# A change to a kernel

A Trainium2 kernel in raw Bass. Each change is traced through the code before it is run; then its result is given, and at the end why.

## The inputs

From the reference program:

~~~python
D_MODEL = 1024
BATCH = 1
SEQ = 1024
DEPTH = 2
HEAD_DIM = 64
N_MIXERS = 4
HEADS_PER_MIXER = D_MODEL // (N_MIXERS * HEAD_DIM)
GROUP_WIDTH = HEADS_PER_MIXER * HEAD_DIM
MIX_WIDTH = N_MIXERS * GROUP_WIDTH
BLOCK = 128
NORM_EPS = 1e-6
MLA_Q_RANK = 192
MLA_KV_RANK = 128
MLA_NOPE = 32
MLA_ROPE = 32
MLA_V = HEAD_DIM
ROPE_BASE = 10000.0
DILATED_PAIRS = ((128, 1), (512, 4), (2048, 16))
DIL_ALIGN = BLOCK * 16
SWA_WINDOW = 128
SWA_KV_HEADS = 2
SWA_GROUP = HEADS_PER_MIXER // SWA_KV_HEADS
N_GROUPS = 4
EXPERTS_PER_GROUP = 8
N_EXPERTS = N_GROUPS * EXPERTS_PER_GROUP
TOP_K = 2
D_EXPERT = 256
EXPERT_BLOCK = 128
IN_SPLITS = (MLA_Q_RANK, MLA_KV_RANK, MLA_ROPE, 3 * GROUP_WIDTH, 3 * GROUP_WIDTH, HEADS_PER_MIXER, GROUP_WIDTH, 2 * SWA_KV_HEADS * HEAD_DIM)
IN_WIDTH = sum(IN_SPLITS)
kernel_name = 'hybrid_headgroup_mla_dilated_fox_swa_hmoe'
_drawn_inputs = setup_inputs
def setup_inputs(seed: int = 0) -> dict:
    key = jax.random.key(seed)
    ks = jax.random.split(key, 20)
    def nrm(k, shape, scale):
        return jax.random.normal(k, shape, jnp.float32) * scale
    def gain(k, shape):
        return 1.0 + 0.02 * jax.random.normal(k, shape, jnp.float32)
    H = HEADS_PER_MIXER
    return {
        'x': nrm(ks[0], (BATCH, SEQ, D_MODEL), 1.0),
        'norm1_g': gain(ks[1], (DEPTH, D_MODEL)),
        'w_in': nrm(ks[2], (DEPTH, D_MODEL, IN_WIDTH), D_MODEL ** -0.5),
        'mla_gcq': gain(ks[3], (DEPTH, MLA_Q_RANK)),
        'mla_gckv': gain(ks[4], (DEPTH, MLA_KV_RANK)),
        'mla_wuq': nrm(ks[5], (DEPTH, MLA_Q_RANK, H * (MLA_NOPE + MLA_ROPE)), MLA_Q_RANK ** -0.5),
        'mla_wukv': nrm(ks[6], (DEPTH, MLA_KV_RANK, H * (MLA_NOPE + MLA_V)), MLA_KV_RANK ** -0.5),
        'qk_gq': gain(ks[7], (DEPTH, N_MIXERS, HEAD_DIM)),
        'qk_gk': gain(ks[8], (DEPTH, N_MIXERS, HEAD_DIM)),
        'fox_bf': 2.0 + 0.5 * jax.random.normal(ks[9], (DEPTH, H), jnp.float32),
        'sink': nrm(ks[10], (DEPTH, H), 0.5),
        'w_o': nrm(ks[11], (DEPTH, MIX_WIDTH, D_MODEL), 0.5 * MIX_WIDTH ** -0.5),
        'norm2_g': gain(ks[12], (DEPTH, D_MODEL)),
        'w_rg': nrm(ks[13], (DEPTH, D_MODEL, N_GROUPS), D_MODEL ** -0.5),
        'b_rg': nrm(ks[14], (DEPTH, N_GROUPS), 0.01),
        'w_re': nrm(ks[15], (DEPTH, D_MODEL, N_EXPERTS), D_MODEL ** -0.5),
        'b_re': nrm(ks[16], (DEPTH, N_EXPERTS), 0.01),
        'w1': nrm(ks[17], (DEPTH, N_EXPERTS, D_MODEL, D_EXPERT), D_MODEL ** -0.5),
        'w3': nrm(ks[18], (DEPTH, N_EXPERTS, D_MODEL, D_EXPERT), D_MODEL ** -0.5),
        'w2': nrm(ks[19], (DEPTH, N_EXPERTS, D_EXPERT, D_MODEL), D_EXPERT ** -0.5),
    }
def setup_inputs(seed=0):
    import zlib
    import numpy as np
    out = dict(_drawn_inputs(seed))
    spreads = {}
    factors = {'norm1_g': 2.763,
     'mla_gcq': 6.918,
     'mla_gckv': 5.742,
     'qk_gq': 3.596,
     'qk_gk': 4.575,
     'sink': 8.0}
    for name, (base, spread) in spreads.items():
        noise = np.random.default_rng([zlib.crc32(name.encode()), seed]).standard_normal(out[name].shape)
        drawn = base * np.exp(spread * noise) if base else spread * noise
        out[name] = jnp.asarray(drawn.astype(out[name].dtype))
    for name, factor in factors.items():
        out[name] = (out[name] * factor).astype(out[name].dtype)
    return out
~~~

## The kernel

This version passes the check below. Parts that the changes do not touch are left out, as marked.

~~~python
import itertools
from contextlib import ExitStack
import concourse.bass as bass
from concourse import mybir
ALU = mybir.AluOpType
ACT = mybir.ActivationFunctionType
AX = mybir.AxisListType
F32 = mybir.dt.float32
I32 = mybir.dt.int32
U32 = mybir.dt.uint32
P = 128
EPS = 1e-6
NEG = -1e30
HD = 64
HEADS = 4
MIXERS = 4
# ... lines 17 to 25 left out
        self.sem, self.per_pass = sem, per_pass
    def at(self, done, k):
        return done * self.per_pass + k
def trunk(nc, ins, consts, scratch, out):
    x_in = ins["x"]
    _, SEQ, D = x_in.shape
    L = ins["w_o"].shape[0]
    NT = SEQ // P
    KT = D // P
# ... lines 35 to 47 left out
    with ctx:
# ... lines 49 to 58 left out
        ident, ones, upto, before = (fixed[:, n * P:(n + 1) * P] for n in range(4))
        iota = fixed[:, 4 * P:5 * P]
        after = itertools.accumulate((5 * P, NT * NROPE, 1, 2 * NT, 1, 1))
# ... lines 62 to 88 left out
        s.NT = NT
# ... lines 90 to 133 left out
        s.before = before
# ... lines 135 to 168 left out
        attend_sems = attend_signals(s)
# ... lines 170 to 176 left out
        s.attend_sems = attend_sems
# ... lines 178 to 180 left out
        for layer in range(L):
            with nc.Block() as block:
                project(nc, s, project_sems, layer, block)
                attend(nc, s, attend_sems, layer, block)
# ... lines 185 to 193 left out
def keep_busy(pe, s, bank, count, cols=512):
# ... lines 195 to 206 left out
def load_w_in(sp, s, g, layer, chunks=range(len(CHUNKS))):
# ... lines 208 to 213 left out
    NT = s.NT
# ... lines 215 to 255 left out
def load_y(sp, s, g, t):
# ... lines 257 to 259 left out
    for a, b, place in ((0, 768, outer), (768, 1024, inner)):
        sp.dma_start(place, rows[:, :, a:b]).then_inc(g.x[t % 2].sem, 16)
def project(nc, s, g, layer, block):
    P_, NT, KT = P, s.NT, s.KT
    D = s.D
    x_t = [s.r_tile[:, j * 1024:(j + 1) * 1024] for j in range(2)]
# ... lines 266 to 284 left out
    def blockfn(block):
        @block.sync
        def _(sp):
            def load_turned(t):
                sp.dma_start(uT_flat[t % 2], ins["x_turned"][t]).then_inc(g.ux[t % 2].sem, 16)
            if layer == 0:
# ... lines 291 to 293 left out
                sp.dma_start(x_t[1], s.x_f[P:2 * P]).then_inc(g.x[1].sem, 16)
# ... lines 295 to 300 left out
            for t in range(NT):
                j = t % 2
                if layer > 0:
                    sp.wait_ge(g.xa.sem, g.xa.at(layer - 1, 4 * (t + 1)))
                    sp.dma_start(s.out_f[t * P:(t + 1) * P], x_t[j]).then_inc(g.xs[j].sem, 16)
                if t + 2 < NT and layer == 0:
                    sp.wait_ge(g.x_sq.sem, g.x_sq.at(0, t + 1))
                    sp.dma_start(x_t[j], s.x_f[(t + 2) * P:(t + 3) * P]).then_inc(g.x[j].sem, 16)
                    sp.wait_ge(g.mm.sem, g.mm.at(0, 6 * (t + 1)))
                    load_turned(t + 2)
                elif t + 2 < NT:
# ... lines 312 to 316 left out
                    sp.dma_start(x_t[j], s.h_dram[(t + 2) * P:(t + 3) * P]).then_inc(g.x[j].sem, 16)
# ... lines 318 to 378 left out
        def _(act):
# ... lines 380 to 391 left out
            def tile(i, j, last):
                t = 2 * i + j
                def evac(c):
# ... lines 395 to 406 left out
                    if c == 4:
                        nc.scalar.activation(s.fg[:, t, :], bk[b][:, 384:388], ACT.Copy,
                                             scale=s.rx[:, j, 2:3]).then_inc(g.mo.sem, 1)
                    nc.scalar.activation(dst, bk[b][:, 0:(384 if c == 4 else CHUNKS[c])], ACT.Copy,
                                         scale=s.rx[:, j, 2:3]).then_inc(g.mo.sem, 1)
# ... lines 412 to 433 left out
                for n in range(3):
                    q = 64 if n == 1 else P
                    nc.scalar.activation(latT[j][0:q, n, :], bk[5][0:q, n * P:(n + 1) * P], ACT.Copy,
                                         scale=s.gain_lat[0:q, n:n + 1]).then_inc(g.lo.sem, 1)
# ... lines 438 to 451 left out
        def _(dve):
            dve.wait_ge(g.small.sem, g.small.at(layer, 16))
            nc.vector.memset(s.junk[:, 2:3], 0.0).then_inc(g.ao.sem, 1)
            def add_rows(i, j):
                t = 2 * i + j
                dve.wait_ge(g.x[j].sem, x_loads(s, layer, i))
                for n, (a, b, place) in enumerate(y_places(s, t)):
                    if n >= 2:
                        dve.wait_ge(g.xa.sem, g.xa.at(layer - 1, 4 * t + n - 1))
                    nc.vector.tensor_tensor(x_t[j][:, a:b], x_t[j][:, a:b], place, ALU.add).then_inc(g.xa.sem, 1)
# ... lines 462 to 545 left out
        def _(pool):
# ... lines 547 to 552 left out
            def scale(t, m):
                n = 8 if m < 3 else 6
                heads = pm[m][:, t, 0:HD * n].rearrange("p (h c) -> p h c", c=HD)
                nc.gpsimd.tensor_tensor(heads, heads, bcast(s.rs[:, t, 8 * m:8 * m + n].unsqueeze(2), [P, n, HD]),
                                        ALU.mult).then_inc(g.sc.sem, 1)
            def rotate(t):
# ... lines 559 to 563 left out
                x1, x2 = hv[:, :, 32:48], hv[:, :, 48:64]
# ... lines 565 to 571 left out
                nc.gpsimd.tensor_tensor(x2, rot[:, 2], rot[:, 3], ALU.add).then_inc(g.rope.sem, 1)
# ... lines 573 to 595 left out
PAIRS = MIXERS * HEADS // 2
MIXER_OF = (1, 0, 2, 3)
# ... lines 598 to 607 left out
        self.bank, self.at = bank, at
# ... lines 609 to 614 left out
        self.items, at = [], 0
# ... lines 616 to 620 left out
        self.both = any(x.nk > 512 for x in self.items)
        self.slot = i % 3
        self.groups = [(g, min(4, at - g)) for g in range(0, at, 4)]
def plan_steps(nt):
    steps = []
# ... lines 626 to 633 left out
def plan_ring(steps):
# ... lines 635 to 642 left out
    ring.append(("norm", (PAIRS - 1, 1), "a"))
# ... lines 644 to 653 left out
def heads_at(st):
    if st.pair + 1 == PAIRS:
# ... lines 656 to 659 left out
def attend_signals(s):
    sig = s.counted
    NT = s.NT
    steps = plan_steps(NT)
    ring = plan_ring(steps)
    n = len(steps)
# ... lines 666 to 669 left out
    g.lw = sig("earlier_keys_biased", sum(it.qb > 0 for st in steps if st.m == 2 for it in st.items))
# ... lines 671 to 673 left out
    g.wo = sig("w_o_loaded", 16)
    g.lg = sig("logits_done", n)
    g.mx = sig("logits_biased", sum(len(st.items) for st in steps))
    g.nf = sig("sink_floors", sum(len(st.items) for st in steps if st.window) // 2)
    g.ex = sig("weights_ready", sum(len(st.items) for st in steps))
# ... lines 679 to 684 left out
    g.rd = sig("denominators_inverted", 2 * PAIRS)
    g.dw = sig("denominators_stored", 16 * 2 * PAIRS)
    g.dr = [sig(f"denominators_spread{j}", 32 * PAIRS) for j in range(2)]
    g.cw = sig("gate_sums_stored", 16)
    g.cu = [sig(f"gate_sums_spread{h}", 16) for h in range(HEADS)]
    g.on = sig("heads_out", 2 * PAIRS)
    g.nm = sig("heads_normalised", 2 * PAIRS)
    return g
def attend(nc, s, g, layer, block):
    NT, SEQ = s.NT, s.SEQ
# ... lines 695 to 697 left out
    steps = plan_steps(NT)
    ring = plan_ring(steps)
    ring_at = {(kind, key): n for n, (kind, key, _) in enumerate(ring)}
# ... lines 701 to 706 left out
    def spread_to(n):
        if n >= 2 * PAIRS - 4:
# ... lines 709 to 730 left out
    def last_of(pair):
        return sum(st.pair <= pair for st in steps)
    def items_to(i):
        return sum(len(st.items) for st in steps[:i + 1])
    def step_of(pair, qb):
        return next(st for st in steps if st.pair == pair and qb in st.qbs)
# ... lines 737 to 740 left out
        sem = g.ra if who == "a" else g.rv
# ... lines 742 to 744 left out
    def groups_done(i, who):
        n = ring_at["w", (i, len(steps[i].groups) - 1)]
        return emptied(n, who)
    def spread_denominators(sp, pair, half):
# ... lines 749 to 753 left out
        if n >= 2:
            sp.wait_ge(g.nm.sem, g.nm.at(layer, n - 1))
# ... lines 756 to 758 left out
    def normalise(pool, pair, half):
# ... lines 760 to 763 left out
        nc.gpsimd.tensor_tensor(mine, mine, spread_to(n).rearrange("p (t n) -> p t n", n=P),
                                ALU.mult).then_inc(g.nm.sem, 1)
    s.spread_denominators, s.normalise = spread_denominators, normalise
    @block.sync
    def _(sp):
# ... lines 769 to 776 left out
        for st in steps:
# ... lines 778 to 783 left out
            if st.k == 0 and st.pair == 4:
                sp.wait_ge(g.pv.sem, g.pv.at(layer, last_of(3)))
                sp.dma_start(s.w_o, s.ins["w_o"][layer].rearrange("(k p) n -> p k n", p=P)).then_inc(g.wo.sem, 16)
# ... lines 787 to 798 left out
    def _(pe):
# ... lines 800 to 839 left out
        def logits(st):
# ... lines 841 to 847 left out
            for n, qb in enumerate(st.qbs):
# ... lines 849 to 867 left out
        def values(st):
# ... lines 869 to 873 left out
            for n, qb in enumerate(st.qbs):
# ... lines 875 to 890 left out
        for i in range(AHEAD):
            logits(steps[i])
        for st in steps:
            if st.i + AHEAD < len(steps):
                logits(steps[st.i + AHEAD])
            for n in range(len(st.groups)):
                transpose_weights(st, n)
            if st.i > 0:
                values(steps[st.i - 1])
# ... lines 900 to 907 left out
        values(steps[-1])
        turn_denominators(PAIRS - 1, 1)
    @block.gpsimd
    def _(pool):
# ... lines 912 to 918 left out
        for st in steps:
            for pair, half in norm_at(st):
                if 2 * pair + half < 2 * PAIRS - 2:
# ... lines 922 to 927 left out
    def _(act):
        act.wait_ge(gp.gq.sem, gp.gq.at(layer, 1))
        for q in (1, 3):
            a, half = q // 2, q % 2
            act.wait_ge(g.tp.sem, g.tp.at(layer, q + 1))
            nc.scalar.activation((qT, kT)[a][0][:, 512 * half:512 * half + 512], ring_bank("qk", (0, q)), ACT.Copy,
                                 scale=s.gain_qk[:, MIXERS * a + MIXER_OF[0]:MIXERS * a + MIXER_OF[0] + 1]).then_inc(
                                     g.ra.sem, 1)
        def forget_gates():
# ... lines 937 to 939 left out
            nc.scalar.activation(s.fox[:, 1], s.fox[:, 1], ACT.Exp, scale=-1.0).then_inc(g.fxa.sem, 1)
            act.wait_ge(g.fxa.sem, g.fxa.at(layer, 2))
            nc.scalar.activation(s.fox[:, 2], s.fox[:, 1], ACT.Ln, bias=s.ones[:, 0:1]).then_inc(g.fxa.sem, 1)
        def exponentials(st):
            x = st.pair % 2
            for n, it in enumerate(st.items):
# ... lines 946 to 951 left out
                nc.scalar.activation(p, p, ACT.Exp, bias=top, scale=-1.0,
# ... lines 953 to 985 left out
        for i in range(AHEAD):
            exponentials(steps[i])
        for st in steps:
            for n in range(0, len(st.groups), 2):
                weights_out(st, n)
                if n == 0 and st.i + AHEAD < len(steps):
                    exponentials(steps[st.i + AHEAD])
# ... lines 993 to 999 left out
        heads_done(PAIRS - 1, 1)
    @block.vector
    def _(dve):
# ... lines 1003 to 1009 left out
        def forget_and_max(st):
            x = st.pair % 2
            lower = [it for it in st.items if it.qb > 0]
            for it in lower:
                at, nk = 512 * it.bank, it.nk - P
                nc.vector.tensor_tensor_reduce(
                    out=weights[st.slot][:, it.at * P:it.at * P + nk],
                    in0=s.bank_pairs[it.j][:, at:at + nk], in1=cum_keys[x][it.j][:, 0:nk], scale=1.0, scalar=3e38,
                    op0=ALU.add, op1=ALU.min, accum_out=floor[:, x, it.j, it.qb:it.qb + 1]).then_inc(g.lw.sem, 1)
            if lower:
                done = sum(it.qb > 0 for sp_ in steps[:st.i + 1] if sp_.m == 2 for it in sp_.items)
                dve.wait_ge(g.lw.sem, g.lw.at(layer, done))
            for it in st.items:
                at, nk = 512 * it.bank, it.nk - P
                nc.vector.tensor_tensor_reduce(
                    out=weights[st.slot][:, it.at * P + nk:it.at * P + nk + P],
                    in0=s.bank_pairs[it.j][:, at + nk:at + nk + P], in1=cum_diag[x][it.j][:, nk:nk + P], scale=1.0,
                    scalar=floor[:, x, it.j, it.qb:it.qb + 1] if it.qb > 0 else 3e38,
                    op0=ALU.add, op1=ALU.min, accum_out=negmax[:, x, it.j, it.qb:it.qb + 1]).then_inc(g.mx.sem, 1)
        def bias_and_max(st):
# ... lines 1030 to 1039 left out
            if st.i >= 3:
                last = ring_at["w", (st.i - 3, len(steps[st.i - 3].groups) - 1)]
# ... lines 1042 to 1045 left out
            for n, it in enumerate(st.items):
                at = 512 * it.bank
                nc.vector.tensor_tensor_reduce(
                    out=weights[st.slot][:, it.at * P:(it.at + it.nb) * P],
                    in0=s.bank_pairs[it.j][:, at:at + it.nk], in1=tab(st, it), scale=1.0, scalar=3e38,
# ... lines 1051 to 1101 left out
        for i in range(AHEAD):
            bias_and_max(steps[i])
        for st in steps:
# ... lines 1105 to 1107 left out
            if st.i + AHEAD < len(steps):
                bias_and_max(steps[st.i + AHEAD])
# ... lines 1110 to 1117 left out
        invert(PAIRS - 1, 1)
# ... lines 1119 to 1130 left out
SETS = 7
# ... lines 1132 to 1136 left out
def plan_units(experts_n):
# ... lines 1138 to 1154 left out
    left_by = {r: max(n for n, u in enumerate(units) if r in u.ranks) for r in needed}
    place = {r: (c, 0) for c, r in enumerate(needed[:SETS])}
    first_loads, todo = [(c, r) for c, r in enumerate(needed[:SETS])], needed[SETS:]
    for n, u in enumerate(units):
        u.sets, u.loads = [place[r] for r in u.ranks], []
        for r in u.ranks:
            if left_by[r] == n and todo:
                c, use = place[r]
                place[todo[0]] = (c, use + 1)
# ... lines 1164 to 1167 left out
def route_signals(s):
    sig = s.counted
    NT, E = s.NT, s.E
# ... lines 1171 to 1174 left out
    g.wo = sig("output_projected", NT - 2 * SQUARES)
    g.tc = sig("weights_combined", 4)
    g.sc = sig("rows_combined", 4 * SQUARES)
    g.pp = sig("pair_products", 7 * SQUARES)
    g.fc = sig("first_products_copied", SQUARES)
    g.su = sig("pair_sums", SUMS * SQUARES)
# ... lines 1181 to 1191 left out
    g.pl = sig("place_steps", PLACE_STEPS * NT)
    g.tb = sig("slots_summed", NT)
    g.gd = sig("gate_differences", 2 * NT)
    g.ge = sig("gate_exps", 2 * NT)
# ... lines 1196 to 1240 left out
def weight_sets(s, last_layer):
    n13, n2 = s.KT * 2 * s.F, s.F // P * s.D
    n = n13 + n2
    at = s.KT * s.coff[-1] + s.KT * CHUNKS[-1] - 2 * n
# ... lines 1245 to 1248 left out
    tiles = whole(s.r_tile[:, s.NT * s.D - n:s.NT * s.D])
# ... lines 1250 to 1252 left out
    return [middle, low, split, after_w_o, beside, *((top, tiles) if last_layer else (tiles, top))]
def tiles_at_sets(s, last_layer):
    return range(s.NT if last_layer else s.F // P)
CHOICE_STEPS, PLACE_STEPS, GATE_STEPS, RANK_STEPS = 14, 6, 6, 8
SQUARES, SUMS = 3, 9
def route_experts(nc, s, g, layer):
    NT, KT, D, R, NG, E, F = s.NT, s.KT, s.D, s.R, s.NG, s.E, s.F
# ... lines 1260 to 1266 left out
    x_t = pair_of(8192, D)
    hT = [a.rearrange("p (k n) -> p k n", k=KT) for a in pair_of(10240, D)]
    squares = w[:, 21248:21248 + D]
    at = [12288]
# ... lines 1271 to 1279 left out
    both, upto_now = [take(E) for _ in range(2)], [take(E) for _ in range(2)]
# ... lines 1281 to 1298 left out
    h_t = [s.r_tile[:, t * D:(t + 1) * D] for t in range(NT)]
    mix = [a.rearrange("p (k n) -> p k n", k=KT) for a in h_t]
    half, wide = KT // 2, D // 2
    b11, b12, b21, b22 = (s.w_o[:, half * a:half * (a + 1), wide * b:wide * (b + 1)] for a in range(2) for b in range(2))
    at_top = s.KT * s.coff[-1] + s.KT * CHUNKS[-1] - 3 * half * wide
    combined = [s.r_win[:, at_top + half * wide * n:at_top + half * wide * (n + 1)] for n in range(3)]
    combined.append(s.extra[:, 0:half * wide])
    t1, t2, t3, n4 = (a.rearrange("p (k n) -> p k n", k=half) for a in combined)
# ... lines 1307 to 1313 stand in the diff
    xg = pair_of(8192, D)
    xT = hT
    sil, hid = pair_of(21248, F), pair_of(21248 + 2 * F, F)
# ... lines 1317 to 1329 left out
    def load_x(eng, t):
        src = s.x_f if layer == 0 else s.out_f
        if layer > 0:
            xs = s.project_sems.xs[t % 2]
            eng.wait_ge(xs.sem, xs.at(layer - 1, 16 * (t // 2 + 1)))
        eng.dma_start(x_t[t % 2], rows(src, t)).then_inc(g.x[t % 2].sem, 16)
    with nc.Block() as block:
        @block.sync
        def _(sp):
            load_x(sp, 0)
            load_x(sp, 1)
# ... lines 1341 to 1344 left out
            s.spread_denominators(sp, PAIRS - 1, 1)
            if layer == 0:
                sp.reg_mov(s.reloads, 0)
            with passes(sp):
# ... lines 1349 to 1351 left out
                def load_w13(c, e):
                    for n, name in enumerate(("w1", "w3")):
# ... lines 1354 to 1358 left out
                for c, e in first_loads[:AT_ONCE]:
                    if c == AFTER_W_O:
                        sp.wait_ge(g.h.sem, g.h.at(layer, NT))
                    if c == SPLIT:
                        sp.wait_ge(g.pp.sem, g.pp.at(layer, 7 * SQUARES))
# ... lines 1364 to 1369 left out
                for n, (c, e) in enumerate(ranked):
# ... lines 1371 to 1377 left out
                for n in range(U):
# ... lines 1379 to 1388 left out
                    if n == U - 2:
                        sp.wait_ge(g.ym.sem, g.ym.at(done, n))
                        for t in tiles_at_sets(s, last_layer):
                            sp.dma_start(h_t[t], rows(s.h_dram, t)).then_inc(g.hb.sem, 16)
# ... lines 1393 to 1402 left out
            if last_layer:
# ... lines 1404 to 1406 left out
                for t in range(NT):
                    sp.wait_ge(g.ad.sem, 2 * (t + 1))
                    sp.dma_start(rows(s.out_f, t), h_t[t]).then_inc(g.st.sem, 16)
                sp.wait_ge(g.st.sem, 16 * NT)
        @block.gpsimd
        def _(pool):
            def combine(p, first, last):
# ... lines 1414 to 1416 left out
                for n in range(first, last):
                    to, a, b, op, read_by = sums[n]
                    if p > 0:
# ... lines 1420 to 1426 stand in the diff
            combine(0, 0, 1)
            s.normalise(pool, PAIRS - 1, 0)
            combine(0, 1, 4)
            s.normalise(pool, PAIRS - 1, 1)
            for p in range(1, SQUARES):
# ... lines 1432 to 1463 left out
                next_round(pool)
        @block.tensor
# ... lines 1466 to 1475 stand in the diff
                if part == 7:
                    mm.then_inc(g.wo.sem, 1)
            def pair_part(p, part):
                n, k0 = part // 2, 2 * (part % 2)
                a11, a12, a21, a22 = quarters(p)
                rows, weights, bank = ((a11, b11, 0), (a12, b21, 1), (s3, t3, 2), (s2, t2, 3), (a22, n4, 1), (s1, t1, 2),
# ... lines 1482 to 1493 stand in the diff
                    if n in combined_rows:
                        pe.wait_ge(g.sc.sem, g.sc.at(layer, 4 * p + combined_rows[n]))
                    if n in combined_weights:
                        pe.wait_ge(g.tc.sem, g.tc.at(layer, combined_weights[n]))
                rows = rows.rearrange("p (k n) -> p k n", k=half)
                for k in range(k0, k0 + 2):
                    mm = pe.matmul(bk[bank][:, :], rows[:, k, :], weights[:, k, :], start=(k == 0),
                                   stop=(k == half - 1))
                if k0 == 2:
                    mm.then_inc(g.pp.sem, 1)
            def transpose_h(t):
                pe.wait_ge(g.h.sem, g.h.at(layer, t + 1))
                if t > 0:
                    pe.wait_ge(g.xo.sem, g.xo.at(layer, 2 * t))
                    pe.wait_ge(g.lc.sem, g.lc.at(layer, t))
                xs = h_t[t].rearrange("p (q k) -> p k q", k=KT)
                for k in range(KT):
                    mm = pe.transpose(bk[4 + k // 4][:, (k % 4) * P:(k % 4 + 1) * P], xs[:, k, :], s.ident[:, :])
                mm.then_inc(g.hT.sem, 1)
            def router_logits(t):
                pe.wait_ge(g.xo.sem, g.xo.at(layer, 2 * t + 2))
                if t == 0:
                    pe.wait_ge(g.wr.sem, g.wr.at(layer, 32))
                for k in range(KT):
                    part = HD * (k % 2)
                    mm = pe.matmul(bk[5][part:part + R, 0:P], w_r[:, k, :], hT[t % 2][:, k, :], start=(k < 2),
                                   stop=(k >= KT - 2))
# ... lines 1521 to 1526 stand in the diff
                j = t % 2
                pe.wait_ge(g.ch.sem, g.ch.at(layer, CHOICE_STEPS * (t + 1) - 1))
                if t > 0:
                    pe.wait_ge(g.pl.sem, g.pl.at(layer, PLACE_STEPS * t))
                pe.matmul(bk[6][:, 64:64 + E], s.before[:, :], both[j], start=True, stop=False)
                pe.matmul(bk[6][:, 64:64 + E], s.ones[:, :], upto_now[1 - j], start=False, stop=True).then_inc(
                    g.ps.sem, 1)
            def sum_slots(t):
                j, last = t % 2, t == NT - 1
                pe.wait_ge(g.pl.sem, g.pl.at(layer, PLACE_STEPS * (t + 1)))
                if not last:
                    pe.wait_ge(g.gv.sem, g.gv.at(layer, GATE_STEPS * (t + 1)))
                for k in range(2):
                    mm = pe.matmul(bk[7][:, 0:P], code[j][:, k, :], place1[j][:, k, :],
                                   start=False, stop=(last and k == 1))
                mm.then_inc(g.tb.sem, 1)
# ... lines 1543 to 1565 left out
                rank_slots(bk[6], 0, slice(2 * E, P), 0)
                return rank_slots(bk[6], 1, slice(2 * E, P), 1)
            pe.matmul(bk[7][:, 0:P], s.ident[:, :], bcast(s.junk[:, 0:1], [P, P]), start=True, stop=False)
# ... lines 1569 to 1619 stand in the diff
            project_part(t + 1, 6)
            sum_slots(t - 1)
            project_part(t + 1, 7)
            count_pairs(t)
# ... lines 1624 to 1626 left out
            router_logits(t + 1)
            turn_logits(t + 1)
            sum_slots(t)
            keep_busy(pe, s, bk[1], 2)
            count_pairs(t + 1)
# ... lines 1632 to 1638 left out
            sum_slots(NT - 1)
# ... lines 1640 to 1719 left out
        def _(act):
            if not last_layer:
                load_tables(act, s, s.project_sems, layer + 1)
# ... lines 1723 to 1731 stand in the diff
                nc.scalar.activation(s.rx[:, t % 2, 1:2], s.rx[:, t % 2, 0:1], ACT.Sqrt,
                                     bias=s.eps[:, 0:1]).then_inc(g.rt.sem, 1)
            def gate_exps(t):
                j = t % 2
                act.wait_ge(g.gd.sem, g.gd.at(layer, 2 * t + 2))
                nc.scalar.activation(eg[j], dg[j], ACT.Exp, accum_out=sums[j][:, 0:1]).then_inc(g.ge.sem, 1)
                nc.scalar.activation(sums[j][:, 1:2], sums[j][:, 3:4], ACT.Exp).then_inc(g.ge.sem, 1)
            def copy_turned(t):
                act.wait_ge(g.lt.sem, g.lt.at(layer, t + 1))
                if t >= 2:
                    act.wait_ge(g.lm.sem, g.lm.at(layer, t - 1))
                nc.scalar.activation(turned[t % 2][0:HD + R, :], bk[5][0:HD + R, 0:P], ACT.Copy).then_inc(g.lc.sem, 1)
            def copy_product(p):
                act.wait_ge(g.pp.sem, g.pp.at(layer, 7 * p + 1))
# ... lines 1746 to 1756 stand in the diff
                done = count(act)
                def first_half(n):
                    j, col = n % 2, units[n].col
# ... lines 1760 to 1762 left out
                    nc.scalar.activation(y_t[j][:, 0:512], bk[6][:, :], ACT.Copy,
                                         scale=slot_gates[:, col:col + 1]).then_inc(g.ya.sem, 1)
                act.wait_ge(g.sg.sem, g.sg.at(done, 1) + layer)
                for n in range(U):
                    j, col = n % 2, E + units[n].col
                    act.wait_ge(g.hm.sem, g.hm.at(done, n + 1))
                    nc.scalar.activation(sil[j], bk[2 + j][:, 0:F], ACT.Silu,
                                         scale=slot_gates[:, col:col + 1]).then_inc(g.sl.sem, 1)
# ... lines 1771 to 1776 left out
                next_round(act)
        @block.vector
        def _(dve):
# ... lines 1780 to 1792 stand in the diff
                    (x11, x11, u2, 1, 0), (h11, x11, bk[1], 2, 1), (x2, x2, twice(bk[2]), 3, 0),
                    (u2, u2, bk[3], 4, 0), (x12, x12, u2, 4, 4), (x2, x2, twice(u2), 4, 4),
# ... lines 1795 to 1803 stand in the diff
                    dve.wait_ge(g.sc.sem, g.sc.at(layer, 4 * p + 3))
                if earlier:
                    dve.wait_ge(g.su.sem, g.su.at(layer, SUMS * p + earlier))
                done = v.tensor_tensor(to, a, b, ALU.add)
                if n <= SUMS:
                    done.then_inc(g.su.sem, 1)
                else:
                    done.then_inc(g.h.sem, 2)
            def evac_hT(t):
                dve.wait_ge(g.hT.sem, g.hT.at(layer, t + 1))
                if t == 1:
                    normal = s.attend_sems.nm
                    dve.wait_ge(normal.sem, normal.at(layer, 2 * PAIRS))
                for half in range(2):
                    v.tensor_tensor(
# ... lines 1819 to 1824 stand in the diff
                j = t % 2
                n = [0]
                def step(ins):
                    n[0] += 1
                    ins.then_inc(g.ch.sem, 1)
                def link(ins):
                    step(ins)
                    dve.wait_ge(g.ch.sem, g.ch.at(layer, CHOICE_STEPS * t + n[0]))
                dve.wait_ge(g.r.sem, g.r.at(layer, t + 1))
                dve.wait_ge(g.lm.sem, g.lm.at(layer, t + 1))
                step(v.scalar_tensor_tensor(out=gl[:, t, 0:NG], in0=bk[6][:, 0:NG], scalar=rr[:, t, 0:1],
                                            in1=s.route_b[:, 0:NG], op0=ALU.mult, op1=ALU.add))
                link(v.scalar_tensor_tensor(out=lg[j], in0=bk[6][:, NG:R], scalar=rr[:, t, 0:1],
                                            in1=s.route_b[:, NG:R], op0=ALU.mult, op1=ALU.add))
                link(v.max(gm[:, t, :], gl[:, t, :]))
                link(v.max_index(gi[j], gm[:, t, :], gl[:, t, :]))
                link(v.tensor_copy(gif[j], gi[j][:, 0:1]))
                link(v.tensor_scalar(other[j], s.iota[:, 0:NG], gif[j], -1.0, ALU.is_equal, ALU.add))
                link(v.scalar_tensor_tensor(out=masked[j].rearrange("p (g e) -> p g e", g=NG),
                                            in0=bcast(other[j].unsqueeze(2), [P, NG, s.PER]), scalar=BIG,
                                            in1=lg[j].rearrange("p (g e) -> p g e", g=NG),
                                            op0=ALU.mult, op1=ALU.add))
                link(v.max(em[:, t, :], masked[j]))
                link(v.max_index(ei[j], em[:, t, :], masked[j]))
                link(v.tensor_copy(eif[:, t, :], ei[j][:, 0:2]))
                step(v.tensor_scalar(masks[j][:, 0, :], s.iota[:, 0:E], eif[:, t, 0:1], None, ALU.is_equal))
                link(v.tensor_scalar(masks[j][:, 1, :], s.iota[:, 0:E], eif[:, t, 1:2], None, ALU.is_equal))
                link(v.tensor_tensor(both[j], masks[j][:, 0, :], masks[j][:, 1, :], ALU.add))
                step(v.tensor_tensor(upto_now[j], upto_now[1 - j], both[j], ALU.add))
                assert n[0] == CHOICE_STEPS, n[0]
                step2 = v.tensor_tensor(dg[j], gl[:, t, 0:NG], bcast(gm[:, t, 0:1], [P, NG]), ALU.subtract)
                step2.then_inc(g.gd.sem, 1)
                v.tensor_tensor(sums[j][:, 3:4], em[:, t, 1:2], em[:, t, 0:1], ALU.subtract).then_inc(g.gd.sem, 1)
            def place(t):
                j = t % 2
                n = [0]
                def step(ins):
                    n[0] += 1
                    ins.then_inc(g.pl.sem, 1)
                def link(ins):
                    step(ins)
                    dve.wait_ge(g.pl.sem, g.pl.at(layer, PLACE_STEPS * t + n[0]))
                if t >= 2:
                    dve.wait_ge(g.tb.sem, g.tb.at(layer, t - 1))
                for k in range(2):
                    step(v.tensor_scalar(code[j][:, k, 0:E], masks[j][:, k, :], s.targets[:, 2 * t + k:2 * t + k + 1],
                                         None, ALU.mult))
                if t == NT - 1:
                    v.memset(code[j][:, :, 2 * E:P], 0.0)
                dve.wait_ge(g.ps.sem, g.ps.at(layer, t + 1))
                link(v.tensor_tensor(prod[j], masks[j], bcast(bk[6][:, 64:64 + E].unsqueeze(1), [P, 2, E]), ALU.mult))
                link(v.tensor_reduce(rel[:, t, :], prod[j], AX.X, ALU.add))
                step(v.tensor_scalar(place1[j][:, 0, :], s.iota, rel[:, t, 0:1], None, ALU.is_equal))
                step(v.tensor_scalar(place1[j][:, 1, :], s.iota, rel[:, t, 1:2], None, ALU.is_equal))
                assert n[0] == PLACE_STEPS, n[0]
            def weigh(t):
                j = t % 2
                n = [0]
                def step(ins):
                    n[0] += 1
                    ins.then_inc(g.gv.sem, 1)
                def link(ins):
                    step(ins)
                    dve.wait_ge(g.gv.sem, g.gv.at(layer, GATE_STEPS * t + n[0]))
                dve.wait_ge(g.ge.sem, g.ge.at(layer, 2 * t + 2))
                link(v.scalar_tensor_tensor(out=sums[j][:, 2:3], in0=sums[j][:, 1:2], scalar=1.0,
                                            in1=sums[j][:, 0:1], op0=ALU.add, op1=ALU.mult))
                link(v.reciprocal(gates[:, t, 0:1], sums[j][:, 2:3]))
                link(v.tensor_tensor(gates[:, t, 1:2], gates[:, t, 0:1], sums[j][:, 1:2], ALU.mult))
                for k in range(2):
                    step(v.tensor_scalar(code[j][:, k, 2 * E:3 * E], masks[j][:, k, :], gates[:, t, k:k + 1], None,
                                         ALU.mult))
                step(v.tensor_scalar(code[j][:, :, 3 * E:4 * E], masks[j], rr[:, t, 0:1], None, ALU.mult))
                assert n[0] == GATE_STEPS, n[0]
# ... lines 1899 to 1945 left out
            dve.wait_ge(s.attend_sems.wo.sem, s.attend_sems.wo.at(layer, 16))
            for n, (to, a, b) in enumerate(((t1, b12, b11), (t3, b22, b12), (t2, b22, t1), (n4, b21, t2))):
# ... lines 1948 to 1990 stand in the diff
            dve.wait_ge(g.tb.sem, g.tb.at(layer, NT))
            v.tensor_copy(slots_t[:, :], bk[7][:, 0:P]).then_inc(g.t0.sem, 1)
            dve.wait_ge(g.p0.sem, g.p0.at(layer, 1))
# ... lines 1994 to 2005 left out
            weigh(NT - 1)
# ... lines 2007 to 2013 left out
            with passes(dve):
# ... lines 2015 to 2042 left out
                def next_codes(part):
                    n = 2 * NT
                    def wide(a, cols):
# ... lines 2046 to 2049 left out
                    if part == 0:
                        v.tensor_tensor(here, along(E), wide(flat[1], E), ALU.is_equal).then_inc(g.nv.sem, 1)
                        v.memset(next_code[:, :, E:2 * E], 0.0).then_inc(g.nv.sem, 1)
                        v.tensor_tensor(next_place, along(P), wide(flat[0], P), ALU.is_equal).then_inc(g.nv.sem, 1)
                    else:
                        dve.wait_ge(g.nv.sem, g.nv.at(done, 3))
                        for c in (2, 3):
                            v.tensor_tensor(next_code[:, :, E * c:E * (c + 1)], here, wide(flat[c], E),
                                            ALU.mult).then_inc(g.nv.sem, 1)
                        dve.wait_ge(g.nv.sem, g.nv.at(done, 5))
                        v.tensor_tensor(here, here, wide(s.targets, E), ALU.mult).then_inc(g.nv.sem, 1)
# ... lines 2061 to 2085 left out
            if last_layer:
                for t in range(NT):
                    dve.wait_ge(g.yg[t].sem, 32)
                    for k in range(2):
                        v.tensor_tensor(h_t[t], h_t[t], yg[t][k], ALU.add).then_inc(g.ad.sem, 1)
# ... lines 2091 to 2107 left out
    mult = sum(((dist >= 0) & (dist <= w) & (dist % dl == 0)).astype(np.float64)
               for w, dl in ((128, 1), (512, 4), (2048, 16)))
# ... lines 2110 to 2149 left out
def kernel(**inputs):
# ... lines 2151 to 2164 left out
    scratch = {
        "h": nc.dram_tensor("residual", (seq, d), F32, kind="Internal").ap(),
        "den": nc.dram_tensor("denominators", (depth, 2 * PAIRS, 2, seq // P // 2, P), F32, kind="Internal").ap(),
# ... lines 2168 to 2173 left out
~~~

## The check

Each version is built for the chip and then run in the instruction-level simulator with its race detector on. The run must end, and the outputs must be finite and agree with the reference within bounds. A version can fail by a data race, a semaphore race, a deadlock, NaN or inf, wrong values, a read of memory that it has not written, or a refusal by the build. The simulator fills memory that was never written with NaN and refuses most reads of bytes that still belong to an earlier tile. The race detector takes semaphore waits and drains, with what follows from them, as order. Queue order serves between TensorE's matmuls and transposes, except in the row-tile case below; on another engine it does not order a compute instruction's write after an earlier compute instruction's read, whatever the distance. It also counts as data races, when nothing orders them, two engines on one PSUM bank and 32-partition quadrant, reads included; two matmuls from different row tiles of one tiling mode into one bank and quadrant; and two Pool instructions in which different Q7 cores both read or both write the same 16 partitions, the cores being counted from each operand's start partition. A wait on an engine's compute instruction covers its earlier compute instructions. Most reads of SBUF or PSUM bytes last written under another tensor's name are refused, padding included.

## Change 1, to the kernel above

~~~diff
--- before.py
+++ after.py
@@ -1307,7 +1307,7 @@
     s1, s2, s3, s4 = (s.extra[:, half * (wide + P * n):half * (wide + P * (n + 1))] for n in range(4))
     u2 = s.r_win[:, 0:wide]
     def quarters(p):
-        return [h_t[2 * p + a][:, wide * b:wide * (b + 1)] for a in range(2) for b in range(2)]
+        return [h_t[2 * p + 1 + a][:, wide * b:wide * (b + 1)] for a in range(2) for b in range(2)]
     w13 = [a.rearrange("p (c k n) -> p c k n", c=2, k=KT) for a, _ in weight_sets(s, last_layer)]
     w2 = [a.rearrange("p (k n) -> p k n", k=F // P) for _, a in weight_sets(s, last_layer)]
     y_t = pair_of(6144, D)
@@ -1420,7 +1420,7 @@
                         pool.wait_ge(g.pp.sem, g.pp.at(layer, 7 * (p - 1) + read_by))
                     if n > 0:
                         pool.wait_ge(s.attend_sems.nm.sem, s.attend_sems.nm.at(
-                            layer, 2 * PAIRS - 1 + 2 * p // (NT // 2)))
+                            layer, 2 * PAIRS - 1 + (2 * p + 2) // (NT // 2)))
                     if n > 1:
                         pool.wait_ge(g.sc.sem, g.sc.at(layer, 4 * p + n))
                     nc.gpsimd.tensor_tensor(to, a, b, op).then_inc(g.sc.sem, 1)
@@ -1466,10 +1466,13 @@
         def _(pe):
             def project_part(t, part):
                 c, k0 = part // 4, 2 * (part % 4)
-                if t == 2 * SQUARES and part == 0:
+                if t == 0 and part == 3:
+                    normal = s.attend_sems.nm
+                    pe.wait_ge(normal.sem, normal.at(layer, 2 * PAIRS - 1))
+                if t > 0 and part == 0:
                     pe.wait_ge(g.su.sem, g.su.at(layer, SUMS * SQUARES))
-                if t == 2 * SQUARES + 1 and part == 4:
-                    pe.wait_ge(g.h.sem, g.h.at(layer, t - 1))
+                if t > 0 and part == 4:
+                    pe.wait_ge(g.h.sem, g.h.at(layer, t))
                 for k in range(k0, k0 + 2):
                     mm = pe.matmul(bk[2 * (t % 2) + c][:, :], mix[t][:, k, :], s.w_o[:, k, 512 * c:512 * c + 512],
                                    start=(k == 0), stop=(k == KT - 1))
@@ -1482,12 +1485,12 @@
                                        (s4, b22, 3))[n]
                 if n == 1 and k0 == 2:
                     normal = s.attend_sems.nm
-                    pe.wait_ge(normal.sem, normal.at(layer, 2 * PAIRS - 1 + 2 * p // (NT // 2)))
+                    pe.wait_ge(normal.sem, normal.at(layer, 2 * PAIRS - 1 + (2 * p + 2) // (NT // 2)))
                 if k0 == 0:
                     read_by = (SUMS * (p - 1) + 4, SUMS * (p - 1) + 7, SUMS * p, 0, SUMS * p + 2, SUMS * p + 3,
                                SUMS * p + 4)[n]
-                    if n == 3 and p > 0:
-                        pe.wait_ge(g.h.sem, g.h.at(layer, 2 * p))
+                    if n == 3 and p > 0 or n == 0 and p == 0:
+                        pe.wait_ge(g.h.sem, g.h.at(layer, 2 * p + 1))
                     elif read_by > 0:
                         pe.wait_ge(g.su.sem, g.su.at(layer, read_by))
                     combined_rows, combined_weights = {2: 1, 3: 3, 5: 2, 6: 4}, {2: 2, 3: 3, 4: 4, 5: 1}
@@ -1521,6 +1524,8 @@
                 mm.then_inc(g.lt.sem, 1)
             def turn_logits(t):
                 pe.wait_ge(g.lc.sem, g.lc.at(layer, t + 1))
+                if t > 0:
+                    pe.wait_ge(g.pl.sem, g.pl.at(layer, PLACE_STEPS * (t - 1) + 3))
                 pe.matmul(bk[6][:, 0:R], turned[t % 2][0:HD + R, :], both_parts[0:HD + R, :], start=True,
                           stop=True).then_inc(g.lm.sem, 1)
             def count_pairs(t):
@@ -1569,51 +1574,40 @@
             pe.wait_ge(g.bp.sem, g.bp.at(layer, 1))
             s_wo = s.attend_sems.wo
             pe.wait_ge(s_wo.sem, s_wo.at(layer, 16))
-            for part in range(14):
-                pair_part(0, part)
-            for p in range(1, SQUARES):
+            for part in range(8):
+                project_part(0, part)
+            for p in range(SQUARES):
                 def more(*parts):
                     for part in parts:
                         pair_part(p, part)
-                for n, t in enumerate((2 * p - 2, 2 * p - 1)):
-                    at = 7 * n
-                    more(at)
+                tiles = (0,) if p == 0 else (2 * p - 1, 2 * p)
+                more(0, 1)
+                for n, t in enumerate(tiles):
+                    if n == 1:
+                        more(7)
                     transpose_h(t)
-                    more(at + 1, at + 2)
+                    more(*((2, 3) if n == 0 else (8, 9)))
                     router_logits(t)
-                    more(at + 3)
+                    more(4 + 6 * n)
                     turn_logits(t)
-                    more(at + 4)
+                    more(5 + 6 * n)
                     if t > 0:
                         sum_slots(t - 1)
-                    more(at + 5)
+                    more(6 + 6 * n)
                     count_pairs(t)
-                    more(at + 6)
+                more(*(range(7, 14) if p == 0 else (13,)))
             t = 2 * SQUARES
-            project_part(t, 0)
-            transpose_h(t - 2)
-            project_part(t, 1)
-            project_part(t, 2)
-            router_logits(t - 2)
-            project_part(t, 3)
-            turn_logits(t - 2)
-            project_part(t, 4)
-            sum_slots(t - 3)
-            project_part(t, 5)
-            count_pairs(t - 2)
+            project_part(t + 1, 0)
             transpose_h(t - 1)
-            project_part(t, 6)
-            project_part(t, 7)
+            project_part(t + 1, 1)
             router_logits(t - 1)
-            project_part(t + 1, 0)
+            project_part(t + 1, 2)
             turn_logits(t - 1)
-            project_part(t + 1, 1)
-            sum_slots(t - 2)
-            project_part(t + 1, 2)
-            count_pairs(t - 1)
             transpose_h(t)
             project_part(t + 1, 3)
+            sum_slots(t - 2)
             project_part(t + 1, 4)
+            count_pairs(t - 1)
             router_logits(t)
             project_part(t + 1, 5)
             turn_logits(t)
@@ -1723,9 +1717,9 @@
             def scale(t):
                 act.wait_ge(g.h.sem, g.h.at(layer, t + 1))
                 act.dma_start(rows(s.h_dram, t), h_t[t]).then_inc(g.hs.sem, 16)
-                if t < 2 * SQUARES and t % 2 == 0:
-                    load_x(act, t + 2)
-                    load_x(act, t + 3)
+                for n in ((2,) if t == 0 else (t + 2, t + 3) if t % 2 else ()):
+                    if n < NT:
+                        load_x(act, n)
                 nc.scalar.activation(squares, h_t[t], ACT.Square, scale=D ** -0.5,
                                      accum_out=s.rx[:, t % 2, 0:1]).then_inc(g.sq.sem, 1)
                 act.wait_ge(g.sq.sem, g.sq.at(layer, t + 1))
@@ -1746,11 +1740,21 @@
                 if p > 0:
                     act.wait_ge(g.su.sem, g.su.at(layer, SUMS * (p - 1) + 6))
                 nc.scalar.activation(u2, bk[0][:, :], ACT.Copy).then_inc(g.fc.sem, 1)
+            scale(0)
             copy_product(0)
-            for t in range(NT):
+            copy_turned(0)
+            gate_exps(0)
+            for p in range(1, SQUARES + 1):
+                scale(2 * p - 1)
+                if p < SQUARES:
+                    copy_product(p)
+                copy_turned(2 * p - 1)
+                scale(2 * p)
+                gate_exps(2 * p - 1)
+                copy_turned(2 * p)
+                gate_exps(2 * p)
+            for t in range(2 * SQUARES + 1, NT):
                 scale(t)
-                if t % 2 == 0 and 0 < t // 2 + 1 < SQUARES:
-                    copy_product(t // 2 + 1)
                 copy_turned(t)
                 gate_exps(t)
             with passes(act):
@@ -1780,13 +1784,13 @@
             v = nc.vector
             def h_tile(t):
                 j = t % 2
-                dve.wait_ge(g.wo.sem, g.wo.at(layer, t - 2 * SQUARES + 1))
+                dve.wait_ge(g.wo.sem, g.wo.at(layer, 1 if t == 0 else 2))
                 dve.wait_ge(g.x[j].sem, g.x[j].at(layer, 16 * (t // 2 + 1)))
                 v.tensor_tensor(h_t[t], pairs[j][:, :], x_t[j], ALU.add).then_inc(g.h.sem, 1)
             def pair_sum(p, n):
                 h11, h12, h21, h22 = quarters(p)
-                x11, x12, x21, x22 = (x_t[a][:, wide * b:wide * (b + 1)] for a in range(2) for b in range(2))
-                x2 = x_t[1].rearrange("p (c n) -> p c n", c=2)
+                x11, x12, x21, x22 = (x_t[1 - a][:, wide * b:wide * (b + 1)] for a in range(2) for b in range(2))
+                x2 = x_t[0].rearrange("p (c n) -> p c n", c=2)
                 def twice(a):
                     return bcast(a.unsqueeze(1), [P, 2, wide])
                 to, a, b, product, earlier = (
@@ -1795,9 +1799,10 @@
                     (h21, x21, bk[1], 5, 6), (h22, x22, bk[2], 6, 6), (x12, x12, bk[2], 6, 5),
                     (h12, x12, bk[3], 7, 9))[n - 1]
                 dve.wait_ge(g.pp.sem, g.pp.at(layer, 7 * p + product))
-                if n in (1, 3):
-                    j = n // 2
-                    dve.wait_ge(g.x[j].sem, g.x[j].at(layer, 16 * (p + 1)))
+                if n == 1:
+                    dve.wait_ge(g.x[1].sem, g.x[1].at(layer, 16 * (p + 1)))
+                if n == 3:
+                    dve.wait_ge(g.x[0].sem, g.x[0].at(layer, 16 * (p + 2)))
                 if n == 1:
                     dve.wait_ge(g.fc.sem, g.fc.at(layer, p + 1))
                 if n == 2:
@@ -1819,6 +1824,7 @@
                         hT[t % 2][:, 4 * half:4 * half + 4, :], bk[4 + half].rearrange("p (k n) -> p k n", k=4),
                         bcast(s.gain2[:, 4 * half:4 * half + 4].unsqueeze(2), [P, 4, P]),
                         ALU.mult).then_inc(g.xo.sem, 1)
+            def root_hT(t):
                 dve.wait_ge(g.rt.sem, g.rt.at(layer, t + 1))
                 v.reciprocal(rr[:, t, :], bcast(s.rx[:, t % 2, 1:2], [P, 2])).then_inc(g.r.sem, 1)
             def choose(t):
@@ -1948,43 +1954,45 @@
                 if n >= 2:
                     dve.wait_ge(g.tc.sem, g.tc.at(layer, 2 * n - 3))
                 v.tensor_tensor(to, a, b, ALU.subtract).then_inc(g.tc.sem, 1)
-            for n in range(1, SUMS + 2):
-                pair_sum(0, n)
-            for p in range(1, SQUARES):
-                t = 2 * p - 2
+            h_tile(0)
+            for p in range(SQUARES):
+                def add_products(*steps):
+                    for n in steps:
+                        pair_sum(p, n)
+                t = max(0, 2 * p - 1)
                 evac_hT(t)
-                pair_sum(p, 1)
+                root_hT(t)
+                add_products(1, 2)
                 choose(t)
-                pair_sum(p, 2)
-                pair_sum(p, 3)
+                add_products(3)
                 place(t)
                 weigh(t)
-                for n in (4, 5, 6):
-                    pair_sum(p, n)
-                evac_hT(t + 1)
-                pair_sum(p, 7)
-                choose(t + 1)
-                pair_sum(p, 8)
-                pair_sum(p, 9)
-                place(t + 1)
-                weigh(t + 1)
-                pair_sum(p, 10)
+                if p == 0:
+                    add_products(4, 5, 6, 7, 8, 9, 10)
+                else:
+                    add_products(4)
+                    evac_hT(t + 1)
+                    root_hT(t + 1)
+                    add_products(5, 6, 7)
+                    choose(t + 1)
+                    add_products(8, 9)
+                    place(t + 1)
+                    add_products(10)
+                    weigh(t + 1)
             t = 2 * SQUARES
-            evac_hT(t - 2)
-            choose(t - 2)
-            place(t - 2)
-            weigh(t - 2)
             evac_hT(t - 1)
-            h_tile(t)
+            root_hT(t - 1)
             choose(t - 1)
+            evac_hT(t)
             place(t - 1)
             weigh(t - 1)
-            evac_hT(t)
+            root_hT(t)
             choose(t)
             h_tile(t + 1)
             place(t)
             evac_hT(t + 1)
             weigh(t)
+            root_hT(t + 1)
             choose(t + 1)
             place(t + 1)
             rank_experts()
~~~

### Trace

1. Hunks, with NT = 8, KT = 8, SQUARES = 3, SUMS = 9, PAIRS = 8, wide = 512.
- `quarters(p)`: pairs become tiles (1,2), (3,4), (5,6) of `h_t`.
- Pool `combine`: `nm` target 15 + (2p+2)//4.
- `project_part`: now tiles 0 and 7; banks 0,1 and 2,3; waits on `nm`, `su`, `h`.
- `pair_part`: `nm` target as above; `h` wait 2p+1, also for n=0, p=0.
- `turn_logits`: new `pl` wait before writing `bk[6]`.
- PE order: tile 0 first, then pairs, then tile 7.
- ACT `scale`: `load_x` schedule into `x_t[0/1]`.
- ACT order of `scale`, `copy_product`, `copy_turned`, `gate_exps`.
- `h_tile`: `wo` target 1 or 2.
- `pair_sum`: `x_t` roles swapped, `g.x` targets.
- `root_hT` split from `evac_hT` (`rt`, `s.rx`, `rr`).
- DVE order.

2. `g.h` counts: `h_tile(0)` gives 1; `pair_sum(p,10)` adds 2, giving 3, 5, 7; `h_tile(7)` gives 8. `transpose_h(t)` and `scale(t)` need t+1: tiles 1,2 at 3, tiles 5,6 at 7, tile 7 at 8. `wo` has NT − 6 = 2 increments, tile 0 then tile 7, matching `1 if t == 0 else 2`.

3. x loads. SP loads tiles 0 and 1. `scale(0)` loads tile 2 into `x_t[0]` after `h` ≥ 1, and `h_tile(0)` is that buffer's only reader so far. `scale(1)` (`h` ≥ 2, met at 3) loads 3, 4; `scale(3)` loads 5, 6; `scale(5)` loads 7; `scale(7)` loads none. `x[1]` sees tiles 1,3,5,7: `16 * (p + 1)` = 16, 32, 48, and `h_tile(7)` needs 64. `x[0]` sees 0,2,4,6: `16 * (p + 2)` = 32, 48, 64. Each reload follows the `h` increment of the last reader on DVE, so two loads never share a semaphore in flight.

4. Normalisation. Half 0 covers tiles 0–3 (`nm` 15), half 1 tiles 4–7 (16). Targets: p=0: 15 + 2//4 = 15 (tiles 1,2); p=1: 16 (tile 4); p=2: 15 + 6//4 = 16. `project_part(0, 3)` reads k = 6, 7, where the last pair's k = 7 lies, behind `nm` 15. For n=0, `a11` covers k 0–3 only. Pool issues `normalise(…, 1)` before `combine(1, …)`, so the target 16 is reachable on its own queue.

5. Banks 0–3. `project_part(0)` writes banks 0,1; `h_tile(0)` reads them. Pair 0, n=0 writes bank 0 behind `h` ≥ 1, and n=1 (bank 1) comes after that PE wait. Tile 7 writes bank 2 at part 0 behind `su` ≥ 27, which covers `pair_sum(2,9)`, the last reader of `bk[2]`; bank 3 at part 4 behind `h` ≥ 7, which is `pair_sum(2,10)`. n=3, p=1 writes bank 3 behind `h` ≥ 3, its reader in pair 0.

6. Deadlock, p=0. PE: parts 0,1 (`pp` 1), `transpose_h(0)`, parts 2,3 (`pp` 2), `router_logits(0)`, part 4, `turn_logits(0)`, 5 (`pp` 3), 6, `count_pairs(0)`, 7–13. DVE: `evac_hT(0)`, `root_hT(0)` (`rt` from `scale(0)`), sum 1 (`pp` 1, `fc` 1), sum 2 (`pp` 2), `choose(0)` (`lm`), sum 3 (`pp` 3, `x[0]` 32), `place(0)` (`ps`), `weigh(0)` (`ge` from `gate_exps(0)`), sums 4–10. Part 8 needs `su` 2, part 10 `su` 3, part 12 `su` 4 (sum 4 needs `pp` 4 from part 7). Each need is issued earlier on the other side.

7. Deadlock, p=1. Parts 0,1 need `su` 4; `copy_product(1)` follows `scale(1)` and needs `pp` 8, `su` 6. Part 4 needs `su` 9, part 6 `h` 3, `sum_slots(0)` `pl` 6 and `gv` 6: all from trip 0. `count_pairs(1)` needs `choose(1)`, which follows sums 1, 2 (`pp` 8, 9 from parts 1, 3). Part 8 needs `su` 11, part 10 `su` 12, part 12 `su` 13 (sum 4, `pp` 11 from part 7). `weigh(1)` needs `gate_exps(1)`, behind `scale(2)`, which needs only `h` 3. `choose(2)` follows sum 7 (`pp` 13, part 11), and `count_pairs(2)` comes after part 12. No cycle; p=2 has the same shape.

8. Tail. PE: `transpose_h(5)`, `router_logits(5)`, `turn_logits(5)`, `transpose_h(6)` (`xo` 12, `lc` 6), `sum_slots(4)` (`weigh(4)`, issued in trip 2), `count_pairs(5)`, `router_logits(6)` (`xo` 14). DVE: `evac_hT(5)`, `choose(5)`, `evac_hT(6)`, `place(5)` (`ps` 6, `tb` 4). `turn_logits(6)` needs `pl` 33, from `place(5)`. `sum_slots(5)`, part 7, `count_pairs(6)` follow; `h_tile(7)` precedes `place(6)`. All targets are reachable.

9. Bank 6. `place(t−1)` reads it at its third step, `pl` 6(t−1)+3, which is the new wait in `turn_logits(t)`. `count_pairs(t)` writes behind `ch` 14(t+1)−1, covering the `choose(t)` reads. `choose(t)` reads after `lm`, and `count_pairs(t−1)` precedes `turn_logits(t)` on PE in every printed trip; the Trainium skill, "PSUM — Partial Sum Buffer", states that matmuls complete in program order.

10. Does ACT overwrite `s.rx[:, t % 2, 1:2]` before `root_hT(t−2)` reads it? `scale(2)` follows `copy_product(1)` (`su` 6, after `root_hT(0)`). `scale(3)` waits for `h` 4, met at 5, after `root_hT(1)`; this covers `root_hT(2)` for `scale(4)` too. `scale(5)`, `scale(6)` sit behind `h` 7. `scale(7)` follows `gate_exps(6)`, behind `choose(6)`.

11. `scale` writes `squares` every tile; each `scale` is followed by `act.wait_ge(g.sq…)`, so the writes are ordered. `copy_turned(t)` reads bank 5; `transpose_h(t+1)` waits `lc`. `evac_hT(t)` overwrites `hT[t % 2]` after `hT` t+1, which follows `router_logits(t−2)` on PE.

12. `gate_exps(t)` writes `eg[j]`, `sums[j][:, 0:2]` and reads `dg[j]`, `sums[j][:, 3:4]`. `choose(t+2)` rewrites `dg[j]` after `weigh(t)` waited `ge` 2t+2: the order weigh(t) before choose(t+2) holds throughout. `gate_exps(t+2)` waits `gd` from `choose(t+2)`, which covers `weigh(t)`.

13. `h_t` is both PE/Pool input and DVE output. Sum 2 writes `h11` behind `pp` 7p+2 and `sc` 4p+3; sums 7, 8 behind products 5, 6; sum 10 behind product 7. These waits are relative to p and follow the new tiles through `quarters`. The `sums` table of `combine` is left out. `h_tile(0)` writes `h_t[0]` behind `wo` 1, attached to the last matmul reading it.

14. `code[j]`: `weigh(t)` writes columns 2E–4E after `place(t)`, which waited `tb` t−1, i.e. `sum_slots(t−2)`. Moving `weigh(t+1)` behind sum 10 only delays `sum_slots(t+1)`, issued in the next trip after `h` 5.

15. First PE writes to banks 0,1 at `project_part(0, 0)` stand where `pair_part(0, 0)` stood, after the `wo` wait; bank 1 is now written at part 4, after the `nm` 15 wait, later than before in terms of waits. Attention's users of those banks belong to the previous block. `transpose_h(0)` now follows `h` 1 only; earlier users of banks 4,5 belong to the previous block. The `evac_hT` wait on `nm` 16 remains at t=1 and guards `hT[1]`; `evac_hT(0)` writes `hT[0]` after `h_tile(0)`, behind `nm` 15, which orders `normalise(7, 0)`. The placement in `spread_to` is left out.

16. No fault is found in the printed lines. The riskiest new access is `turn_logits(t)` on bank 6 against `place(t−1)`, closed by `PLACE_STEPS * (t - 1) + 3`; next is the early `evac_hT(0)` write, ordered through `nm` 15. The version is expected to pass, with a data race in unprinted aliasing as the residual risk.

Verdict before the run: it passes the check (chance of passing: 77 in 100).

### Result

The version passed the check. It also gave the right result on a Trainium2 chip.

## Why change 1 passed

A near version failed with a data race:

~~~text
PsumBankConflict: PSUM bank conflict (core 0): PE WRITE(banks3) and the earlier DVE READ(banks3) both use PSUM bank 6, partitions 0-31, and nothing orders them: the earlier instruction is DVE instruction #757 and engine PE is only synchronized with DVE instructions through #754.
Prior Instruction I-8281 : DVE TensorTensor wait:S[pairs_counted]>=6 out=[dt.float32@r_proj_set+13258:[[22528, 128], [1, 64]]] in=[dt.float32@r_proj_set+13002:[[22528, 128], [1, 64]], dt.float32@banks3_set+64:[[1024, 128], [0, 2], [1, 32]]] op=AluOpType.mult  update:S[place_steps]++1
[cut]
~~~

From that version to this one:

~~~diff
--- before.py
+++ after.py
@@ -1525,4 +1525,6 @@
             def turn_logits(t):
                 pe.wait_ge(g.lc.sem, g.lc.at(layer, t + 1))
+                if t > 0:
+                    pe.wait_ge(g.pl.sem, g.pl.at(layer, PLACE_STEPS * (t - 1) + 3))
                 pe.matmul(bk[6][:, 0:R], turned[t % 2][0:HD + R, :], both_parts[0:HD + R, :], start=True,
                           stop=True).then_inc(g.lm.sem, 1)
~~~

The riskiest place is PSUM bank 6. `turn_logits(t)` writes `bk[6][:, 0:R]`, and the third step of `place(t-1)` reads `bk[6][:, 64:64 + E]`. The deciding rule comes from the check and from the Trainium skill, "PSUM — Partial Sum Buffer": two engines on one bank and quadrant collide even at disjoint columns.

The kernel before the change issued `place(t - 1)` ahead of `evac_hT(t)`. The `xo` wait in `router_logits(t)` therefore ordered the pair. The change reverses that order for tile 6 alone: `evac_hT(t)`, then `place(t - 1)`. There `xo` ≥ 14 stops short of `place(5)`, and `sum_slots(5)` with its `pl` wait comes after `turn_logits(6)`. The added wait `PLACE_STEPS * (t - 1) + 3`, which is 33, closes the gap.

The near version lacks that wait. Its message shows I-8281 waiting on `pairs_counted` ≥ 6, reading `banks3_set+64` and raising `place_steps`, which is the product in `place(5)`. That read is #757, and PE is synchronized through #754. This fits the second op of `evac_hT(6)` followed by the two `code` steps. The PE write is cut from the message. Between the `xo` wait of `router_logits(6)` and the `pl` wait of `sum_slots(5)`, the printed PE order has one write to bank 6, and it is `turn_logits(6)`. The near version on a chip: not run.

The trace in hindsight. The forecast was right. Steps 8, 9 and 16 decided it, with `pl` 33 for `turn_logits(6)`. The trace did not show that tile 6 is the only trip where `xo` fails to cover the read. Step 7 is false in "sum 7 (`pp` 13, part 11)": sum 7 waits on product 5, so `pp` 12, raised by part 9. The no-cycle finding stands. Three steps rested on left-out lines: step 4 (which tiles each half covers), step 13 (the `sums` table) and step 15 (`spread_to`, earlier users of banks 0, 1, 4, 5). The pass settles those doubts for the check.

To carry over. When DVE steps are reordered around a shared PSUM bank, recheck trip by trip each PE write that was ordered only through another step's semaphore, the loop tail included. Two engines on disjoint columns of one bank and quadrant still need a wait.
